# One encoder step: attention, pooling, squared-ReLU MLP, gated embedding, final norm

A Trainium2 kernel in raw Bass, and a series of changes to it. Each change is traced through the code, then its result is given.

The kernel streams 231 weight units through `raw`; the Scalar engine writes each half's high part to `w_hi`, the Vector engine the remainder to `w_lo`, and the Tensor engine forms three products per tile into four `acc` banks. `hi_done`, `lo_done`, `used` and `taken` order the loads, splits, products and bank readers, while the GpSimd engine does sums, pooling steps and probability scaling beside them. The mixer, output projection, MLP blocks and embedding gate follow one another, with activations kept feature-major in high and low parts of `T` = 320 token columns. RMS factors come from sums of squares over partitions, a Scalar root, and a Vector reciprocal with one Newton refinement, counted by `n_mm`, `n_var`, `n_std` and `n_r`. For the final norm the factors are computed per token in three columns, spread over all partitions into `s_ps`, multiplied into `h` and stored part by part.

## The inputs

The reference program's inputs, by name, type and shape:

~~~text
x_prompt: float32 [1, 256, 2048]
x_sample: float32 [1, 64, 2048]
cache_k: float32 [1, 1, 128, 4, 64]
cache_v: float32 [1, 1, 128, 4, 64]
state_pool: float32 [1, 1, 15, 1024]
p_prompt: float32 [1, 1, 256, 256]
p_sample: float32 [1, 1, 64, 256]
g_mix: float32 [1, 2048]
w_in: float32 [1, 2048, 6656]
attn_sinks: float32 [1, 16]
w_branch_a: float32 [1, 1024, 2048]
pool_group_w: float32 [1, 4, 256, 256]
pool_scale: float32 [1, 1024]
w_branch_b: float32 [1, 1024, 2048]
w_out: float32 [1, 2048, 2048]
g_mlp: float32 [1, 2048]
w_up: float32 [1, 2048, 8192]
w_down: float32 [1, 8192, 2048]
g_ple: float32 [1, 2048]
w_ple_gate: float32 [1, 2048, 2048]
w_ple_proj: float32 [1, 256, 2048]
g_ple_post: float32 [1, 2048]
g_final: float32 [2048]
~~~

## The kernel

This version passes the check below. Parts that the changes do not touch are left out, as marked.

~~~python
from contextlib import ExitStack, contextmanager
import concourse.bass as bass
from concourse import mybir
ALU = mybir.AluOpType
ACT = mybir.ActivationFunctionType
AX = mybir.AxisListType
F32 = mybir.dt.float32
F32R = mybir.dt.float32r
P = 128
D = 2048
SEQ, DEC = 256, 64
T = DEC + SEQ
CHUNK = 64
HD = 64
NH, NKV = 16, 4
FF = 4 * D
PLE = 256
POOL_W = (16, 8, 4, 2)
HIST = max(POOL_W) - 1
EPS = 1e-6
MASK = -1e30
KD = D // P
KA = KD // 2
KP = PLE // P
NPAIR = NKV * HD // P
QPP = KA // NPAIR
FB = 4
KF = FF // P // FB
TILES = 16
UNIT = TILES * P
HALF = UNIT // 2
RAW = 4
SPLIT = 4
BANKS = 4
AHEAD = 2
SPLIT_AFTER = (6, 12)
U_KV = 0
U_Q = U_KV + 2 * NPAIR
U_U = U_Q + KA
U_POOL = U_U + KA
U_MIX = U_POOL + 1
MIX = 6
U_OUT = U_MIX + KA * MIX
U_P0 = U_OUT + KD
U_MLP = U_P0 + 1
U_P1 = U_MLP + (FB - 1) * 2 * KF
U_LAST = U_P1 + 1
U_GATE = U_LAST + 2 * KF
UNITS = U_GATE + KD
C_U = U_U
C_POOL = U_POOL
C_MIX = C_POOL + KA
C_OUT = C_MIX + KA * 8
C_P0 = C_OUT + KD
C_MLP = C_P0 + KD // 2
C_P1 = C_MLP + (FB - 1) * 2 * KF
C_LAST = C_P1 + KD // 2
C_GATE = C_LAST + 2 * KF
assert RAW == 4 and not any(c % BANKS for c in (C_U, C_POOL, C_MIX, C_OUT, C_P0, C_MLP, C_P1, C_LAST, C_GATE))
KX = 3 * CHUNK + SEQ
NB = T // CHUNK
KEYS = 2 * CHUNK
def window(b):
    return 0 if b == 0 else CHUNK * (b + 1)
PL = 2 * HIST + T
PL_S, PL_P = HIST, 2 * HIST + DEC
GROUPS = [(b, p) for p in range(NPAIR) for b in range(NB)]
NG = len(GROUPS)
STEPS = NG + 3
U_STEP = U_Q + QPP
assert U_STEP + STEPS - 1 == U_POOL
DOUBLINGS = [POOL_W[c * P * len(POOL_W) // (KA * P)].bit_length() - 1 for c in range(KA)]
DOUBLED = [sum(DOUBLINGS[:c + 1]) for c in range(KA)]
@contextmanager
def fours(eng, first, end):
    with eng.Fori(0, (end - first) // 4, 1) as k:
        yield k * 4 + first
LAST_BLOCKS = (0, P, T - P)
LAST_NEW = (0, P, 2 * P)
NL = len(LAST_BLOCKS)
Y_PARTS = ((0, 2), (2, 6), (6, 11), (11, KD))
def small_ready(eng, used, full, u, n, o):
    if o % 4 == 3:
        eng.wait_ge(used, 2 * u + o // 4 + 1)
    else:
        eng.wait_ge(full, 6 * n + 3 * (o // 4) + o % 4 + 1)
def encoder_step(nc, x, cache_k, cache_v, hist, p_in, weights, gains, post_scale, sinks, alibi,
                 inv_count, ident_in, y, kv_prompt, kv_sample, pool_out):
    ctx = ExitStack()
    with ctx:
        def sb(name, cols, dt=F32, on=ctx):
            return on.enter_context(nc.sbuf_tensor(name, [P, cols], dt))
        def psum(name):
            return ctx.enter_context(nc.psum_tensor(name, [P, 512], F32))
        def sem(name):
            return ctx.enter_context(nc.semaphore(name))
# ... lines 97 to 106 left out
            bias = sb("bias", KA * KEYS, F32, early)
            prob = sb("prob", 3 * QPP * KEYS, F32, early)
            prob_t = sb("prob_t", 2 * QPP * P, F32, early)
            odd_sum = prob_t[:, 0:T]
            mx, neg, rs, es, rec = (sb(n, NG * QPP, F32, early) for n in ("mx", "neg", "rs", "es", "rec"))
        xb_hi, xb_lo = sb("xb_hi", KD * T, F32R), sb("xb_lo", KD * T, F32R)
        with ExitStack() as early:
            a_hi, a_lo = sb("a_hi", KA * T, F32R, early), sb("a_lo", KA * T, F32R, early)
            with ExitStack() as earlier:
                q = sb("q", 2 * KA * T, F32, earlier)
            b_hi, b_lo = sb("b_hi", KA * T, F32R, early), sb("b_lo", KA * T, F32R, early)
        e = sb("e", KD * T)
        p_raw = sb("p_raw", KP * T)
        p_hi, p_lo = sb("p_hi", KP * T, F32R), sb("p_lo", KP * T, F32R)
        e_sq = sb("e_sq", T)
        diag = sb("diag", NL * P)
        last_var, last_r = sb("last_var", NL), sb("last_r", NL)
        sb("unused", 4 * KA * T - KD * T - 3 * KP * T - T - NL * (P + 2))
        with ExitStack() as early:
            pline = sb("pline", 2 * PL, F32, early)
            pacc = sb("pacc", 2 * PL, F32, early)
            pfix = sb("pfix", HIST, F32, early)
            icnt = sb("icnt", len(POOL_W) * HIST, F32, early)
            hst = sb("hst", KA * HIST, F32, early)
            tail = sb("tail", KA * 2 * HIST, F32, early)
        sg = sb("sg", 4 * T)
        ple = sb("ple", T)
        re = sb("re", T)
        tv = sb("tv", 2 * T)
        sq = sb("sq", 2 * T)
        sumsq, esum = sb("sumsq", T), sb("esum", T)
        r = sb("r", T)
        ones, ident = sb("ones", P), sb("ident", P)
        g_all = sb("g_all", 5 * KD)
        G_MIX, G_MLP, G_PLE, G_POST, G_FIN = range(5)
        pscale = sb("pscale", KA)
        sink = sb("sink", KA)
        def gain(g, c):
            return g_all[:, bass.ds(g * KD + c, 1)]
        def tt(c):
            return bass.ds(c * T, T)
        def duo(t, parity):
            return t[:, parity * T:(parity + 1) * T]
        def x_square(c):
            return duo(tv if c & 2 else sq, c % 2)
# ... lines 152 to 157 left out
        used = sem("used")
        full = sem("full")
        taken = sem("taken")
        first_in = [sem(f"first_in{u}") for u in range(AHEAD)]
        x_in = [sem(f"x_in{i}") for i in range(4)]
        gains_in, const_in = sem("gains_in"), sem("const_in")
        kv_cache = sem("kv_cache")
        h_in = sem("h_in")
        p_loaded = sem("p_loaded")
        out_small = sem("out_small")
        y_out = sem("y_out")
        fill = sem("fill")
        xh, xl = sem("xh"), sem("xl")
        xs = sem("xs")
        xadd, xodd = sem("xadd"), sem("xodd")
        n_mm = sem("n_mm")
        n_var = sem("n_var")
        n_first = sem("n_first")
        n_std = sem("n_std")
        n_r = sem("n_r")
        v_tr, v_copy = sem("v_tr"), sem("v_copy")
        q_zero = sem("q_zero")
        line_a = sem("line_a")
        line_s = sem("line_s")
        dbl = sem("dbl")
        p_d = sem("p_d")
        ph, pl = sem("ph"), sem("pl")
        bh = sem("bh")
        at_qk = sem("at_qk")
        at_s = sem("at_s")
        at_c = sem("at_c")
# ... lines 189 to 192 left out
        at_t, at_tc = sem("at_t"), sem("at_tc")
        at_o = sem("at_o")
        at_h, at_l = sem("at_h"), sem("at_l")
        ms = sem("ms")
        mv = sem("mv")
        ml = sem("ml")
        fh, fl = sem("fh"), sem("fl")
        fs, fa = sem("fs"), sem("fa")
        hc = sem("hc")
        zero = sem("zero")
        eh, el = sem("eh"), sem("el")
        e_s, e_add = sem("e_s"), sem("e_add")
        uh, ul = sem("uh"), sem("ul")
        gs = sem("gs")
        gv = sem("gv")
        diag_done = sem("diag_done")
        spread = sem("spread")
        yv = sem("yv")
        CONSTS = 16 * 6
        block = ctx.enter_context(nc.Block())
        @block.sync
        def _(sp):
            def load(u, slot):
                nc.sync.dma_start(raw[:, slot * UNIT:(slot + 1) * UNIT],
                                  weights[bass.ds(u * P, P), :]).then_inc(raw_in[slot], 16)
            def load_half(u, half, done):
                cols = half * HALF
                nc.sync.dma_start(raw[:, u * UNIT + cols:u * UNIT + cols + HALF],
                                  weights[u * P:(u + 1) * P, cols:cols + HALF]).then_inc(done, 16)
            def load_x(i):
                part = slice(i * 4 * T, (i + 1) * 4 * T)
                nc.sync.dma_start(h[:, part], x[:, part]).then_inc(x_in[i], 16)
            nc.sync.dma_start(g_all[:, :], gains).then_inc(gains_in, 16)
            load_half(0, 0, first_in[0])
            load_x(0)
            load_x(1)
            load_half(0, 1, raw_in[0])
            load_x(2)
            load_x(3)
            load_half(1, 0, first_in[1])
            load_half(1, 1, raw_in[1])
            load(2, 2)
            for dst, src in ((pscale, post_scale), (sink, sinks), (icnt, inv_count), (ident, ident_in),
                             (hst, hist), (bias, alibi)):
                nc.sync.dma_start(dst[:, :], src).then_inc(const_in, 16)
            load(3, 3)
            with fours(sp, RAW, UNITS - UNITS % RAW) as u:
                for s in range(RAW):
                    sp.wait_ge(lo_done, 2 * u + (2 * s - 2 * RAW + 2))
                    load(u + s, s)
            for u in range(UNITS - UNITS % RAW, UNITS):
                sp.wait_ge(lo_done, 2 * (u - RAW) + 2)
                load(u, u % RAW)
        @block.gpsimd
        def _(pool):
            nc.gpsimd.memset(odd_sum, 0.0).then_inc(xodd, 1)
            for n in range(KD // 2):
                pool.wait_ge(xs, 2 * n + 2)
                pool.wait_ge(xodd, n + 1)
                nc.gpsimd.tensor_tensor(odd_sum, odd_sum, x_square(2 * n + 1), ALU.add).then_inc(xodd, 1)
            nc.gpsimd.memset(q[:, :], 0.0).then_inc(q_zero, 1)
            def probabilities(g):
                pool.wait_ge(at_r, g + 1)
                pg = prob[:, (g % 3) * QPP * KEYS:(g % 3 + 1) * QPP * KEYS].rearrange("p (c k) -> p c k", c=QPP)
                of = rec[:, g * QPP:(g + 1) * QPP].unsqueeze(2).broadcast_to([P, QPP, KEYS])
                nc.gpsimd.tensor_tensor(pg, pg, of, ALU.mult).then_inc(at_p, 1)
            for g in range(U_U - U_STEP - 1):
                probabilities(g)
            n = 0
            for c in range(KA):
                src = pline[:, (c % 2) * PL:(c % 2 + 1) * PL]
                pool.wait_ge(line_a, c + 1)
                pool.wait_ge(taken, C_U + c + 1)
                for k in range(DOUBLINGS[c]):
                    s = 1 << k
                    if k == 0 and c >= 2:
                        pool.wait_ge(p_d, 2 * c - 2)
                    if k == 1 and c:
                        pool.wait_ge(p_d, 2 * c)
                    dst = pacc[:, (n % 2) * PL:(n % 2 + 1) * PL]
                    if n:
                        pool.wait_ge(dbl, n)
                    nc.gpsimd.tensor_tensor(dst[:, 2 * s - 1:PL], src[:, 2 * s - 1:PL], src[:, s - 1:PL - s],
                                            ALU.add).then_inc(dbl, 1)
                    n += 1
                    src = dst
                if U_U - U_STEP - 1 + c < NG:
                    probabilities(U_U - U_STEP - 1 + c)
            for c in range(KD):
                pool.wait_ge(taken, (C_P0 if c < KD // 2 else C_P1 - KD // 2) + c + 1)
                if c:
                    pool.wait_ge(e_add, c)
                nc.gpsimd.tensor_tensor(e_sq[:, :], e[:, tt(c)], e[:, tt(c)], ALU.mult).then_inc(e_s, 1)
                pool.wait_ge(e_s, c + 1)
                nc.gpsimd.tensor_tensor(esum[:, :], esum[:, :], e_sq[:, :], ALU.add).then_inc(e_add, 1)
        @block.tensor
        def _(pe):
            def unit(u, parity, chunk, bank, depth, x_hi, x_lo, moving=None, ready=None, inner=False):
                for t in range(TILES):
                    o, k = divmod(t, depth)
                    half = t // 8
                    if t % 8 == 0:
                        pe.wait_ge(lo_done, 2 * u + (half + 1))
                    if k == 0 and not (isinstance(chunk, int) and chunk + o < BANKS):
                        pe.wait_ge(taken, chunk + (o - BANKS + 1))
                    if ready:
                        ready(o, k)
                    at = (2 * parity + half) * HALF + (t % 8) * P
                    out = acc[(bank + o) % BANKS][:, 0:T]
                    m = moving(o, k) if moving else k
                    nc.tensor.matmul(out, w_hi[:, at:at + P], x_hi[:, m * T:(m + 1) * T], start=k == 0, stop=False)
                    nc.tensor.matmul(out, w_hi[:, at:at + P], x_lo[:, m * T:(m + 1) * T], start=False, stop=False)
                    mm = nc.tensor.matmul(out, w_lo[:, at:at + P], x_hi[:, m * T:(m + 1) * T],
                                          start=False, stop=k == depth - 1)
                    if t % 8 == 7:
                        mm.then_inc(used, 1)
                    elif inner and k == depth - 1:
                        mm.then_inc(full, 1)
            def partition_sum(n, *sources):
                if n >= 2:
                    pe.wait_ge(n_var, n - 1)
                for i, src in enumerate(sources):
                    mm = nc.tensor.matmul(sums[n % 2][:, 0:T], ones[:, :], src,
                                          start=i == 0, stop=i == len(sources) - 1)
                mm.then_inc(n_mm, 1)
            def step(i):
                if 0 <= i - 3 < NG:
# ... lines 320 to 326 left out
                    for side in range(2):
                        at = (b * NPAIR + p) * P + side * HD
                        out = o_ps[side * HD:(side + 1) * HD, 0:QPP * CHUNK].rearrange("d (c t) -> d c t", c=QPP)
                        mm = nc.tensor.matmul(out, vt[:, at:at + HD], src[:, :, side, :], start=True, stop=True)
                    mm.then_inc(at_o, 1)
                if 0 <= i - 2 < NG:
                    g = i - 2
# ... lines 334 to 336 left out
                    for c in range(QPP):
                        at = ((g % 3) * QPP + c) * KEYS
                        mm = nc.tensor.transpose(t_ps[:, c * P:(c + 1) * P], prob[:, at:at + KEYS], ident[:, :])
                    mm.then_inc(at_t, 1)
                if i < NG:
                    b, p = GROUPS[i]
                    if i:
                        pe.wait_ge(at_s, i)
                    else:
                        pe.wait_ge(v_copy, 3)
                    if b == 0:
                        pe.wait_ge(taken, U_Q + (p + 1) * QPP)
                    kc = p * KX + window(b)
                    for c in range(QPP):
                        qc = ((p * QPP + c) * NB + b) * P
                        mm = nc.tensor.matmul(s_ps[:, c * KEYS:(c + 1) * KEYS], q[:, qc:qc + P],
                                              kx[:, kc:kc + KEYS], start=True, stop=True)
                    mm.then_inc(at_qk, 1)
            for u in range(U_KV, U_STEP):
                unit(u, u % 2, u, u % BANKS, KD, xa_hi, xa_lo,
                     ready=(lambda o, k: pe.wait_ge(xl, k + 1)) if u == 0 else None)
                if u == 2:
                    pe.wait_ge(xadd, KD // 2)
                    pe.wait_ge(xodd, KD // 2 + 1)
                    partition_sum(0, sumsq[:, :], odd_sum)
            pe.wait_ge(taken, U_Q)
            pe.wait_ge(kv_cache, 32)
            pe.wait_ge(const_in, CONSTS)
            for n in range(NB * NPAIR):
                b, p = divmod(n, NPAIR)
                at = p * KX + window(b)
                mm = nc.tensor.transpose((s_ps, t_ps, o_ps)[n // 4][:, (n % 4) * P:(n % 4 + 1) * P],
                                         vx[:, at:at + KEYS], ident[:, :])
                if n % 4 == 3 or n == NB * NPAIR - 1:
                    mm.then_inc(v_tr, 1)
            for u in range(U_STEP, U_POOL):
                unit(u, u % 2, u, u % BANKS, KD, xa_hi, xa_lo)
                step(u - U_STEP)
            unit(U_POOL, U_POOL % 2, C_POOL, 0, 2, d_hi, d_lo, moving=lambda o, k: o // 2 * 2 + k,
                 ready=lambda o, k: pe.wait_ge(pl, o // 2 * 2 + k + 1), inner=True)
            step(STEPS - 1)
            with pe.Fori(0, KA // 2, 1) as j:
# ... lines 379 to 385 left out
            with fours(pe, U_OUT, U_P0) as u:
                for s in range(4):
                    unit(u + s, (U_OUT + s) % 2, u + (s + C_OUT - U_OUT), s, KD, xb_hi, xb_lo,
                         ready=(lambda o, k: pe.wait_ge(ml, 2 + k + 1)) if s == 0 else None)
            def embed(u, chunk):
                unit(u, u % 2, chunk, 0, KP, p_hi, p_lo, moving=lambda o, k: k,
                     ready=lambda o, k: pe.wait_ge(el, k + 1), inner=True)
            embed(U_P0, C_P0)
            pe.wait_ge(fa, 2 + KD)
            partition_sum(1, sumsq[:, :])
            def up_down(u0, c0, n, at, between=None):
                with fours(pe, 0, KF) as i:
                    for s in range(4):
                        unit(i + u0 + s, (at + s) % 2, i + c0 + s, s, KD, xa_hi, xa_lo,
                             ready=(lambda o, k: pe.wait_ge(fl, k + 1)) if s == 0 else None)
                if between:
                    between()
                with fours(pe, 0, KF) as i:
                    for s in range(4):
                        unit(i + u0 + (KF + s), (at + s) % 2, i + c0 + (KF + s), s, KF, xb_hi, xb_lo,
                             ready=(lambda o, k: pe.wait_ge(ul, n + (2 + k + 1))) if s == 0 else None)
            with pe.Fori(0, FB - 1, 1) as b:
                up_down(b * (2 * KF) + U_MLP, b * (2 * KF) + C_MLP, b * KF, U_MLP)
            embed(U_P1, C_P1)
            def embedding_sum():
                pe.wait_ge(e_add, KD)
                partition_sum(2, esum[:, :])
            up_down(U_LAST, C_LAST, (FB - 1) * KF, U_LAST, embedding_sum)
            def gate(u, s, ready=None):
                unit(u + s, (U_GATE + s) % 2, u + (s + C_GATE - U_GATE), s, KD, xa_hi, xa_lo, ready=ready)
            for s in range(4):
                gate(U_GATE, s, (lambda o, k: pe.wait_ge(fl, KD + k + 1)) if s == 0 else None)
                if s == 0:
                    pe.wait_ge(fa, 2 + 2 * KD)
                    partition_sum(3, sumsq[:, :])
            with fours(pe, U_GATE + 4, UNITS) as u:
                for s in range(4):
                    gate(u, s)
            pe.wait_ge(fa, 2 + 3 * KD - 1)
            for i, at in enumerate(LAST_BLOCKS):
                mm = nc.tensor.matmul(m_ps[:, i:i + 1], sumsq[:, at:at + P], ones[:, 0:1], start=True, stop=True)
            mm.then_inc(n_mm, 1)
            pe.wait_ge(fs, 3 * KD)
            for i, at in enumerate(LAST_BLOCKS):
                last = (KD - 1) % 2 * T + at
                mm = nc.tensor.matmul(t_ps[:, i:i + 1], sq[:, last:last + P], ones[:, 0:1], start=True, stop=True)
            mm.then_inc(n_mm, 1)
            for i, at in enumerate(LAST_BLOCKS):
                pe.wait_ge(diag_done, i + 1)
                new = LAST_NEW[i]
                mm = nc.tensor.matmul(s_ps[:, new:at + P], ones[:, :], diag[:, i * P + new - at:(i + 1) * P],
                                      start=True, stop=True)
            mm.then_inc(spread, 1)
        @block.scalar
        def _(act):
            def split(u, at, halves=range(2)):
                slot = at % RAW
                for half in halves:
                    in_halves = isinstance(u, int) and u < AHEAD
                    if in_halves and half == 0:
                        act.wait_ge(first_in[u], 16)
                    elif half == 0 or in_halves:
                        act.wait_ge(raw_in[slot], rounds(u, at))
                    if not (isinstance(u, int) and u < AHEAD):
                        act.wait_ge(used, 2 * u + (half - SPLIT + 1))
                    dst = (2 * (at % 2) + half) * HALF
                    src = slot * UNIT + half * HALF
                    nc.scalar.activation(w_hi[:, dst:dst + HALF], raw[:, src:src + HALF],
                                         ACT.Copy).then_inc(hi_done, 1)
            def rounds(u, at):
                return 4 * u + (16 - 4 * (at % RAW))
            def ahead(u, at, halves=range(2)):
                split(u + AHEAD, at + AHEAD, halves)
            def root(n, var, out, cols=T):
                act.wait_ge(n_var, n + 1)
                nc.scalar.activation(out[:, 0:cols], var[:, 0:cols], ACT.Sqrt).then_inc(n_std, 1)
# ... lines 462 to 465 left out
            for c in range(KD):
                if c % 4 == 0:
                    act.wait_ge(x_in[c // 4], 16)
                nc.scalar.activation(xa_hi[:, tt(c)], h[:, tt(c)], ACT.Copy, scale=gain(G_MIX, c)).then_inc(xh, 1)
                if c == 7:
                    split(0, 0, [1])
            split(1, 1)
            for c in range(KD):
                if c >= 4:
                    act.wait_ge(*((xodd, c // 2) if c % 2 else (xadd, c // 2 - 1)))
                nc.scalar.activation(x_square(c), h[:, tt(c)], ACT.Square).then_inc(xs, 1)
                if c in SPLIT_AFTER:
# ... lines 478 to 521 left out
            def pool_high(c):
                act.wait_ge(p_d, 2 * c + 2)
                nc.scalar.activation(d_hi[:, tt(c)], duo(tv, c % 2), ACT.Copy).then_inc(ph, 1)
            for u in range(U_STEP, U_U):
                ahead(u, u)
# ... lines 527 to 570 left out
            nc.scalar.dma_start(p_raw[:, :], p_in).then_inc(p_loaded, 16)
            def finish(n, c, g, high, parity):
                square(n, parity)
                nc.scalar.activation(high[:, tt(c)], duo(tv, parity), ACT.Copy, scale=gain(g, c)).then_inc(fh, 1)
                nc.scalar.activation(h[:, tt(c)], duo(tv, parity), ACT.Copy).then_inc(hc, 1)
            def square(n, parity):
                act.wait_ge(fa, n + 1)
                nc.scalar.activation(duo(sq, parity), duo(tv, parity), ACT.Square).then_inc(fs, 1)
            def out_chunks(first, end):
                with fours(act, first, end) as i:
                    for s in range(4):
                        ahead(i + (U_OUT + s), U_OUT + s)
                        act.wait_ge(taken, i + (C_OUT + s + 1))
                        finish(i + s, i + s, G_MLP, xa_hi, s % 2)
# ... lines 585 to 591 left out
            def up(u0, c0, n, at):
                with fours(act, 0, KF) as i:
                    for s in range(4):
                        ahead(i + u0 + s, at + s)
                        act.wait_ge(taken, i + c0 + (s + 1))
                        act.wait_ge(ul, i + n + (s + 1))
                        nc.scalar.activation(duo(sq, s % 2), duo(tv, s % 2), ACT.Square)
                        nc.scalar.activation(xb_hi[:, bass.ds((i + s) * T, T)], duo(tv, s % 2),
                                             ACT.Square).then_inc(uh, 1)
# ... lines 601 to 608 left out
            def last_down(first, end):
                with fours(act, first, end) as i:
                    for s in range(4):
                        ahead(i + (U_LAST + KF + s), U_LAST + KF + s)
                        act.wait_ge(taken, i + (C_LAST + KF + s + 1))
                        finish(i + (KD + s), i + s, G_PLE, xa_hi, s % 2)
            last_down(0, 4)
            root(2, esum, re)
            last_down(4, KD)
            ahead(U_GATE, U_GATE)
            root(3, sumsq, r)
            def gate(n, parity):
                act.wait_ge(taken, n + (C_GATE + 1))
                nc.scalar.activation(duo(tv, parity), duo(tv, parity), ACT.Sigmoid).then_inc(gs, 1)
                if isinstance(n, int) and n == KD - 1:
                    nc.scalar.activation(sg[:, 0:1], ones[:, 0:1], ACT.Sqrt)
                act.wait_ge(gv, 3 * n + 3)
                square(n + 2 * KD, parity)
                nc.scalar.activation(h[:, tt(n)], duo(tv, parity), ACT.Copy, scale=gain(G_FIN, n)).then_inc(hc, 1)
            for c in range(4):
                if c:
                    ahead(U_GATE + c, U_GATE + c)
                gate(c, c % 2)
            with fours(act, 4, KD - 4) as i:
                for s in range(4):
                    ahead(i + (U_GATE + s), U_GATE + s)
                    gate(i + s, s % 2)
            for c in range(KD - 4, KD):
                if c < KD - AHEAD:
                    ahead(U_GATE + c, U_GATE + c)
                gate(c, c % 2)
            root(4, last_var, last_r, NL)
            for i, (a, z) in enumerate(Y_PARTS):
                act.wait_ge(yv, i + 1)
                nc.scalar.dma_start(y[:, a * T:z * T], h[:, a * T:z * T]).then_inc(y_out, 16)
            act.wait_ge(y_out, 16 * len(Y_PARTS))
        @block.vector
        def _(dve):
            def split(u, at, halves=range(2)):
                for half in halves:
                    dve.wait_ge(hi_done, 2 * u + (half + 1))
                    dst = (2 * (at % 2) + half) * HALF
                    src = (at % RAW) * UNIT + half * HALF
                    nc.vector.tensor_tensor(w_lo[:, dst:dst + HALF], raw[:, src:src + HALF],
                                            w_hi[:, dst:dst + HALF], ALU.subtract).then_inc(lo_done, 1)
            def ahead(u, at, halves=range(2)):
                split(u + AHEAD, at + AHEAD, halves)
            def factor(n, var, out, cols=T):
                inverse_root(n, var, out, cols)
                newton(n, var, out, cols)
            def inverse_root(n, var, out, cols=T):
                dve.wait_ge(n_mm, n + 1)
                mean = nc.vector.tensor_scalar(var[:, 0:cols], sums[n % 2][:, 0:cols], 1.0 / D, EPS, ALU.mult, ALU.add)
                if n == 4:
                    mean.then_inc(n_first, 1)
                    dve.wait_ge(n_first, 1)
                    dve.wait_ge(n_mm, n + 2)
                    mean = nc.vector.scalar_tensor_tensor(out=var[:, 0:cols], in0=t_ps[:, 0:cols], scalar=1.0 / D,
                                                          in1=var[:, 0:cols], op0=ALU.mult, op1=ALU.add)
                mean.then_inc(n_var, 1)
                dve.wait_ge(n_std, n + 1)
                nc.vector.reciprocal(out[:, 0:cols], out[:, 0:cols]).then_inc(n_r, 1)
            def newton(n, var, out, cols=T):
                v, f = var[:, 0:cols], out[:, 0:cols]
                dve.wait_ge(n_r, 4 * n + 1)
                nc.vector.tensor_tensor(v, v, f, ALU.mult).then_inc(n_r, 1)
                dve.wait_ge(n_r, 4 * n + 2)
                nc.vector.scalar_tensor_tensor(out=v, in0=v, scalar=-0.5, in1=f,
                                               op0=ALU.mult, op1=ALU.mult).then_inc(n_r, 1)
                dve.wait_ge(n_r, 4 * n + 3)
                nc.vector.scalar_tensor_tensor(out=f, in0=v, scalar=1.5, in1=f,
                                               op0=ALU.add, op1=ALU.mult).then_inc(n_r, 1)
                dve.wait_ge(n_r, 4 * n + 4)
            def clear_sum(n):
                nc.vector.memset(sumsq[:, :], 0.0).then_inc(zero, 1)
                dve.wait_ge(zero, n + 1)
            nc.vector.memset(ones[:, :], 1.0).then_inc(hc, 2)
            dve.wait_ge(hc, 2)
            nc.vector.memset(sumsq[:, :], 0.0).then_inc(fill, 1)
            nc.vector.memset(esum[:, :], 0.0).then_inc(ml, 2)
            dve.wait_ge(ml, 2)
            nc.vector.memset(pline[:, PL_P - HIST:PL_P], 0.0).then_inc(fa, 2)
            nc.vector.memset(pline[:, PL + PL_P - HIST:PL + PL_P], 0.0).then_inc(ul, 2)
            dve.wait_ge(fill, 1)
            dve.wait_ge(fa, 2)
            dve.wait_ge(ul, 2)
            split(0, 0, [0])
            for c in range(KD):
                dve.wait_ge(xh, c + 1)
                nc.vector.scalar_tensor_tensor(out=xa_lo[:, tt(c)], in0=h[:, tt(c)], scalar=gain(G_MIX, c),
                                               in1=xa_hi[:, tt(c)], op0=ALU.mult, op1=ALU.subtract).then_inc(xl, 1)
                if c == 7:
                    split(0, 0, [1])
# ... lines 702 to 714 left out
            for n, line in enumerate((kx, vx)):
                for p in range(NPAIR):
# ... lines 717 to 720 left out
                    nc.vector.tensor_tensor(line[:, at + 3 * CHUNK:at + KX], acc[u][:, DEC:T], r[:, DEC:T],
                                            ALU.mult).then_inc(taken, 1)
                    if u == 0:
                        ahead(2, 2, [1])
# ... lines 725 to 727 left out
            def queries(u):
                dve.wait_ge(used, 2 * u + 2)
                at = (u - U_Q) * 2 * T
                for side in range(2):
                    rows = slice(side * HD, (side + 1) * HD)
                    ins = nc.vector.tensor_tensor(
                        q[rows, at:at + 2 * T].rearrange("p (b s t) -> p b s t", b=NB, s=2)[:, :, side, :],
                        acc[u % BANKS][rows, 0:T].rearrange("p (b t) -> p b t", b=NB),
                        r[rows, :].rearrange("p (b t) -> p b t", b=NB), ALU.mult)
                ins.then_inc(taken, 1)
                ahead(u, u)
# ... lines 739 to 742 left out
            def link(ins):
                small[0] += 1
                ins.then_inc(at_c, 1)
                dve.wait_ge(at_c, small[0])
            def step(i):
# ... lines 748 to 762 left out
                if i < NG:
# ... lines 764 to 770 left out
                    nc.vector.scalar_tensor_tensor(
                        out=pg, in0=s_ps[:, :], scalar=HD ** -0.5,
                        in1=bias[:, p * QPP * KEYS:(p + 1) * QPP * KEYS], op0=ALU.mult, op1=ALU.add).then_inc(at_s, 1)
                    dve.wait_ge(at_s, i + 1)
                    if b == 1:
# ... lines 776 to 781 left out
            def pool_mean(c):
# ... lines 783 to 793 left out
                nc.vector.tensor_tensor(pfix[:, :], sums[:, PL_P:PL_P + HIST], icnt[:, g * HIST:(g + 1) * HIST],
                                        ALU.mult).then_inc(p_d, 1)
                dve.wait_ge(p_d, 2 * c + 1)
                nc.vector.tensor_tensor(out[:, DEC:DEC + HIST], pfix[:, :], line[:, PL_P:PL_P + HIST],
                                        ALU.subtract).then_inc(p_d, 1)
            def pool_low(c):
                dve.wait_ge(ph, c + 1)
                nc.vector.tensor_tensor(d_lo[:, tt(c)], duo(tv, c % 2), d_hi[:, tt(c)], ALU.subtract).then_inc(pl, 1)
            dve.wait_ge(const_in, CONSTS)
            for u in range(U_STEP, U_U):
                queries(u)
                step(u - U_STEP)
            for u in range(U_U, U_POOL):
# ... lines 807 to 812 left out
                nc.vector.tensor_tensor(line[:, PL_S:PL_S + DEC], ps[:, 0:DEC], r[:, 0:DEC], ALU.mult)
                nc.vector.tensor_tensor(line[:, PL_P:PL], ps[:, DEC:T], r[:, DEC:T], ALU.mult).then_inc(taken, 1)
                if c:
                    pool_mean(c - 1)
# ... lines 817 to 821 left out
            for c in range(KA):
# ... lines 823 to 830 left out
                nc.vector.scalar_tensor_tensor(out=b_lo[:, tt(c)], in0=acc[c % BANKS][:, 0:T],
                                               scalar=pscale[:, c:c + 1], in1=b_hi[:, tt(c)], op0=ALU.mult, op1=ALU.subtract).then_inc(taken, 1)
            ahead(U_POOL, U_POOL)
            step(STEPS - 1)
            with dve.Fori(0, KA // 2, 1) as jj:
                for g in range(2):
# ... lines 837 to 840 left out
                    for s in range(4):
                        dve.wait_ge(used, 2 * u + (2 * s + 2))
                        nc.vector.tensor_tensor(sg[:, tt(s)], acc[s][:, 0:T], r[:, :], ALU.mult).then_inc(taken, 1)
                        ahead(u + s, at + s)
                    for s in range(2):
                        dve.wait_ge(used, 2 * u + (2 * 4 + s + 1))
                        dve.wait_ge(ms, j * 4 + (s + 1))
                        nc.vector.tensor_tensor(sg[:, tt(s)], acc[s][:, 0:T], sg[:, tt(s)], ALU.mult).then_inc(taken, 1)
                    ahead(u + 4, at + 4)
                    for s in range(2):
                        dve.wait_ge(used, 2 * u + (2 * 5 + s + 1))
                        dve.wait_ge(ms, j * 4 + (2 + s + 1))
                        nc.vector.tensor_tensor(sg[:, tt(2 + s)], acc[2 + s][:, 0:T], sg[:, tt(2 + s)],
                                                ALU.mult).then_inc(taken, 1)
                        dve.wait_ge(taken, c0 + (6 + s + 1))
                        m = bass.ds((j * 2 + s) * T, T)
# ... lines 857 to 861 left out
            def residual(c, bank, out):
                nc.vector.tensor_tensor(out, h[:, tt(c)], acc[bank][:, 0:T], ALU.add).then_inc(taken, 1)
            def finish(n, c, g, high, low, parity):
                dve.wait_ge(fh, n + 1)
                nc.vector.scalar_tensor_tensor(out=low[:, tt(c)], in0=duo(tv, parity), scalar=gain(g, c),
                                               in1=high[:, tt(c)], op0=ALU.mult, op1=ALU.subtract).then_inc(fl, 1)
                add_square(n, parity)
            def add_square(n, parity):
                dve.wait_ge(fs, n + 1)
                dve.wait_ge(fa, n + 2)
                nc.vector.tensor_tensor(sumsq[:, :], sumsq[:, :], duo(sq, parity), ALU.add).then_inc(fa, 1)
            dve.wait_ge(h_in, 16)
            def out_chunks(first, end):
                with fours(dve, first, end) as i:
                    for s in range(4):
                        c = i + s
                        dve.wait_ge(used, 2 * i + (2 * (U_OUT + s) + 2))
                        dve.wait_ge(hc, c + 1)
                        residual(c, s, duo(tv, s % 2))
                        ahead(i + (U_OUT + s), U_OUT + s)
                        finish(c, c, G_MLP, xa_hi, xa_lo, s % 2)
# ... lines 883 to 887 left out
            def embed(u, n):
                for o in range(KD // 2):
                    small_ready(dve, used, full, u, 1 + n, o)
                    nc.vector.tensor_copy(e[:, tt(n * (KD // 2) + o)], acc[o % BANKS][:, 0:T]).then_inc(taken, 1)
                    if o % 4 == 3:
                        ahead(u, u, [o // 4])
# ... lines 894 to 896 left out
            def up(u0, c0, n, at):
                with fours(dve, 0, KF) as i:
                    for s in range(4):
                        dve.wait_ge(used, 2 * i + 2 * u0 + (2 * s + 2))
                        nc.vector.scalar_tensor_tensor(out=duo(tv, s % 2), in0=acc[s][:, 0:T], scalar=0.0,
                                                       in1=r[:, :], op0=ALU.max, op1=ALU.mult).then_inc(taken, 1)
                        ahead(i + u0 + s, at + s)
                        dve.wait_ge(uh, i + n + (s + 1))
                        m = bass.ds((i + s) * T, T)
                        nc.vector.tensor_tensor(xb_lo[:, m], duo(sq, s % 2), xb_hi[:, m], ALU.subtract).then_inc(ul, 1)
            with dve.Fori(0, FB - 1, 1) as b:
                up(b * (2 * KF) + U_MLP, b * (2 * KF) + C_MLP, b * KF, U_MLP)
# ... lines 909 to 916 left out
            def last_down(first, end):
                with fours(dve, first, end) as i:
                    for s in range(4):
                        dve.wait_ge(used, 2 * i + (2 * (U_LAST + KF + s) + 2))
                        dve.wait_ge(hc, i + (KD + s + 1))
                        residual(i + s, s, duo(tv, s % 2))
                        ahead(i + (U_LAST + KF + s), U_LAST + KF + s)
                        finish(i + (KD + s), i + s, G_PLE, xa_hi, xa_lo, s % 2)
# ... lines 925 to 931 left out
            clear_sum(2)
            def ple_chunk(n, bank, between=None):
                parity = bank % 2
                dve.wait_ge(hc, n + (2 * KD + 1))
                dve.wait_ge(used, 2 * n + (2 * U_GATE + 2))
                nc.vector.tensor_tensor(duo(tv, parity), acc[bank][:, 0:T], r[:, :], ALU.mult).then_inc(taken, 1)
                if between:
                    between()
                nc.vector.scalar_tensor_tensor(out=ple[:, :], in0=e[:, tt(n)], scalar=gain(G_POST, n), in1=re[:, :],
                                               op0=ALU.mult, op1=ALU.mult).then_inc(gv, 1)
                dve.wait_ge(gv, 3 * n + 1)
                dve.wait_ge(gs, n + 1)
                nc.vector.tensor_tensor(ple[:, :], ple[:, :], duo(tv, parity), ALU.mult).then_inc(gv, 1)
                dve.wait_ge(gv, 3 * n + 2)
                nc.vector.tensor_tensor(duo(tv, parity), h[:, tt(n)], ple[:, :], ALU.add).then_inc(gv, 1)
                if not (isinstance(n, int) and n == KD - 1):
                    add_square(n + 2 * KD, parity)
            for c in range(4):
                ple_chunk(c, c, (lambda: ahead(U_GATE + c, U_GATE + c)) if c else None)
            with fours(dve, 4, KD - 4) as i:
                for s in range(4):
                    ple_chunk(i + s, s, lambda: ahead(i + (U_GATE + s), U_GATE + s))
            for c in range(KD - 4, KD):
                ple_chunk(c, c % BANKS, (lambda: ahead(U_GATE + c, U_GATE + c)) if c < KD - AHEAD else None)
            factor(4, last_var, last_r, NL)
            for i in range(NL):
                nc.vector.tensor_scalar(diag[:, i * P:(i + 1) * P], ident[:, :], last_r[:, i:i + 1], None,
                                        ALU.mult).then_inc(diag_done, 1)
            dve.wait_ge(hc, 2 + 3 * KD)
            dve.wait_ge(spread, 1)
            for a, z in Y_PARTS:
                part = h[:, a * T:z * T].rearrange("p (c t) -> p c t", c=z - a)
                nc.vector.tensor_tensor(part, part, s_ps[:, 0:T].unsqueeze(1).broadcast_to([P, z - a, T]),
                                        ALU.mult).then_inc(yv, 1)
def _tiles(w, np):
    i, o = w.shape
    return w.reshape(i // P, P, o // P, P).transpose(2, 1, 0, 3)
def _units(w, np):
    t = _tiles(w, np)
    per = TILES // t.shape[2]
    n = t.shape[0] // per
    return t.reshape(n, per, P, t.shape[2], P).transpose(0, 2, 1, 3, 4).reshape(n, P, UNIT)
def kernel(**inputs):
# ... lines 975 to 1003 left out
    def feature_major(s, p):
        t = np.concatenate([s, p]).T
        return np.ascontiguousarray(t.reshape(-1, P, T).transpose(1, 0, 2)).reshape(P, -1)
    def cols(v):
        return v.reshape(-1, P).T
# ... lines 1009 to 1016 left out
    def cached(c):
        return c[0, 0].reshape(KEYS, NKV * HD)[CHUNK:].T
# ... lines 1019 to 1033 left out
    for name, v in arrays.items():
        v = np.ascontiguousarray(v)
        sent[f"in_{name}"] = v
        args[name] = nc.dram_tensor(f"in_{name}", v.shape, mybir.dt.from_np(v.dtype), kind="ExternalInput").ap()
    for name, shape in outs.items():
        args[name] = nc.dram_tensor(f"out_{name}", shape, F32, kind="ExternalOutput").ap()
    encoder_step(nc, **args)
    got = run_bass_kernel_spmd(nc, [sent], core_ids=[0]).results[0]
    yt = got["out_y"].reshape(P, KD, T).transpose(2, 1, 0).reshape(T, D)
    def rows(v):
        return v.T.reshape(1, 1, KEYS, NKV, HD)
    pool = got["out_pool_out"].reshape(P, KA, 2, HIST).transpose(2, 3, 1, 0).reshape(2, 1, 1, HIST, KA * P)
# ... lines 1046 to 1051 left out
~~~

## The check

Each version is built for the chip and then run in the instruction-level simulator with its race detector on. The run must end, and the outputs must be finite and agree with the reference within bounds. A version can fail by a data race (a PSUM bank conflict among them), a semaphore race, a deadlock, NaN or inf, wrong values, a read of memory that it has not written, or a refusal by the build. The simulator fills memory that was never written with NaN and refuses most reads of bytes that still belong to an earlier tile.

## Change 1, to the kernel above

~~~diff
--- before.py
+++ after.py
@@ -430,11 +430,11 @@
                 last = (KD - 1) % 2 * T + at
                 mm = nc.tensor.matmul(t_ps[:, i:i + 1], sq[:, last:last + P], ones[:, 0:1], start=True, stop=True)
             mm.then_inc(n_mm, 1)
+            pe.wait_ge(n_r, 4 * 5)
             for i, at in enumerate(LAST_BLOCKS):
-                pe.wait_ge(diag_done, i + 1)
                 new = LAST_NEW[i]
-                mm = nc.tensor.matmul(s_ps[:, new:at + P], ones[:, :], diag[:, i * P + new - at:(i + 1) * P],
-                                      start=True, stop=True)
+                mm = nc.tensor.matmul(s_ps[:, new:at + P], last_r[:, i:i + 1].broadcast_to([P, P]),
+                                      ident[:, new - at:P], start=True, stop=True)
             mm.then_inc(spread, 1)
         @block.scalar
         def _(act):
~~~

The change drops the PE waits on `diag_done` and spreads the last factors with a broadcast of `last_r` as stationary operand and a slice of `ident` as moving operand, after one wait on `n_r`. Two things are to be checked: whether `n_r` reaches `4 * 5` only once `last_r` is final, and whether each product puts the right token's factor in each `s_ps` column.

`inverse_root` raises `n_r` once, on the reciprocal, and `newton` raises it three times, each step behind `dve.wait_ge(n_r, 4 * n + 1)` and its successors. A factor takes four counts, so `factor(4, last_var, last_r, NL)` moves `n_r` from 16 to 20. The twentieth count sits on the instruction with `out=f`, where `f` is `last_r[:, 0:3]`. The value `4 * 5` is therefore met by the final write; the `diag` loop behind it only reads `last_r`.

Partition k of column i belongs to token at + k, because `sumsq[:, at:at + P]` and the matching `sq` slice are the stationary operands of the column sums. A matmul gives `lhsT.T @ rhs` (the Trainium skill, "TensorE: Matmul & The Clock Gate"). Every stationary column is `last_r[:, i]`, and moving column j selects partition new - at + j, so `s_ps` column new + j receives token new + j on all 128 rows.

With `at` 0, 128, 192 and `new` 0, 128, 256, the widths are 128, 128 and 64: all 320 columns once. The last product still raises `spread`.

Verdict: it passes the check.

Result: the version passed the check.

## Change 2, on top of change 1

~~~diff
--- before.py
+++ after.py
@@ -78,7 +78,8 @@
 LAST_BLOCKS = (0, P, T - P)
 LAST_NEW = (0, P, 2 * P)
 NL = len(LAST_BLOCKS)
-Y_PARTS = ((0, 2), (2, 6), (6, 11), (11, KD))
+Y_PARTS = ((0, 1), (1, 2), *((c, c + 2) for c in range(2, KD, 2)))
+WARM = 14
 def small_ready(eng, used, full, u, n, o):
     if o % 4 == 3:
         eng.wait_ge(used, 2 * u + o // 4 + 1)
@@ -119,9 +120,8 @@
         p_raw = sb("p_raw", KP * T)
         p_hi, p_lo = sb("p_hi", KP * T, F32R), sb("p_lo", KP * T, F32R)
         e_sq = sb("e_sq", T)
-        diag = sb("diag", NL * P)
         last_var, last_r = sb("last_var", NL), sb("last_r", NL)
-        sb("unused", 4 * KA * T - KD * T - 3 * KP * T - T - NL * (P + 2))
+        sb("unused", 4 * KA * T - KD * T - 3 * KP * T - T - NL * 2)
         with ExitStack() as early:
             pline = sb("pline", 2 * PL, F32, early)
             pacc = sb("pacc", 2 * PL, F32, early)
@@ -170,6 +170,7 @@
         xh, xl = sem("xh"), sem("xl")
         xs = sem("xs")
         xadd, xodd = sem("xadd"), sem("xodd")
+        cleared = sem("cleared")
         n_mm = sem("n_mm")
         n_var = sem("n_var")
         n_first = sem("n_first")
@@ -205,7 +206,6 @@
         uh, ul = sem("uh"), sem("ul")
         gs = sem("gs")
         gv = sem("gv")
-        diag_done = sem("diag_done")
         spread = sem("spread")
         yv = sem("yv")
         CONSTS = 16 * 6
@@ -352,6 +352,10 @@
                         mm = nc.tensor.matmul(s_ps[:, c * KEYS:(c + 1) * KEYS], q[:, qc:qc + P],
                                               kx[:, kc:kc + KEYS], start=True, stop=True)
                     mm.then_inc(at_qk, 1)
+            pe.wait_ge(cleared, 1)
+            for i in range(WARM):
+                nc.tensor.matmul((t_ps, o_ps)[i % 2][:, :], w_lo[:, HALF:HALF + P], w_lo[:, HALF:HALF + 4 * P],
+                                 start=True, stop=True)
             for u in range(U_KV, U_STEP):
                 unit(u, u % 2, u, u % BANKS, KD, xa_hi, xa_lo,
                      ready=(lambda o, k: pe.wait_ge(xl, k + 1)) if u == 0 else None)
@@ -425,11 +429,21 @@
             for i, at in enumerate(LAST_BLOCKS):
                 mm = nc.tensor.matmul(m_ps[:, i:i + 1], sumsq[:, at:at + P], ones[:, 0:1], start=True, stop=True)
             mm.then_inc(n_mm, 1)
+            for m in (P - 1, P // 2):
+                for i in range(3):
+                    nc.tensor.matmul((o_ps, t_ps)[i % 2][0:m, 0:T], w_hi[:, 0:m], xa_hi[:, 0:T], start=True, stop=True)
+            for i in range(3):
+                nc.tensor.matmul((o_ps, t_ps)[i % 2][:, 0:T], w_hi[:, 0:2 * P:2], xa_hi[:, 0:T], start=True, stop=True)
+            for i in range(4):
+                rows = slice(i % 2 * HD, (i % 2 + 1) * HD)
+                nc.tensor.matmul((o_ps, t_ps)[i % 2][:, 0:T], w_hi[rows, 0:P], xa_hi[rows, 0:T], start=True, stop=True)
             pe.wait_ge(fs, 3 * KD)
             for i, at in enumerate(LAST_BLOCKS):
                 last = (KD - 1) % 2 * T + at
                 mm = nc.tensor.matmul(t_ps[:, i:i + 1], sq[:, last:last + P], ones[:, 0:1], start=True, stop=True)
             mm.then_inc(n_mm, 1)
+            for i in range(5):
+                nc.tensor.matmul(o_ps[:, :], w_hi[:, 0:P], xa_hi[:, 0:4 * P], start=True, stop=True)
             pe.wait_ge(n_r, 4 * 5)
             for i, at in enumerate(LAST_BLOCKS):
                 new = LAST_NEW[i]
@@ -623,7 +637,8 @@
                 if isinstance(n, int) and n == KD - 1:
                     nc.scalar.activation(sg[:, 0:1], ones[:, 0:1], ACT.Sqrt)
                 act.wait_ge(gv, 3 * n + 3)
-                square(n + 2 * KD, parity)
+                if not (isinstance(n, int) and n == KD - 1):
+                    square(n + 2 * KD, parity)
                 nc.scalar.activation(h[:, tt(n)], duo(tv, parity), ACT.Copy, scale=gain(G_FIN, n)).then_inc(hc, 1)
             for c in range(4):
                 if c:
@@ -682,6 +697,7 @@
             def clear_sum(n):
                 nc.vector.memset(sumsq[:, :], 0.0).then_inc(zero, 1)
                 dve.wait_ge(zero, n + 1)
+            nc.vector.memset(d_lo[:, 0:4 * P].bitcast(F32), 0.0).then_inc(cleared, 1)
             nc.vector.memset(ones[:, :], 1.0).then_inc(hc, 2)
             dve.wait_ge(hc, 2)
             nc.vector.memset(sumsq[:, :], 0.0).then_inc(fill, 1)
@@ -944,7 +960,11 @@
                 nc.vector.tensor_tensor(ple[:, :], ple[:, :], duo(tv, parity), ALU.mult).then_inc(gv, 1)
                 dve.wait_ge(gv, 3 * n + 2)
                 nc.vector.tensor_tensor(duo(tv, parity), h[:, tt(n)], ple[:, :], ALU.add).then_inc(gv, 1)
-                if not (isinstance(n, int) and n == KD - 1):
+                if isinstance(n, int) and n == KD - 1:
+                    dve.wait_ge(gv, 3 * n + 3)
+                    nc.vector.tensor_tensor(duo(sq, parity), duo(tv, parity), duo(tv, parity),
+                                            ALU.mult).then_inc(fs, 1)
+                else:
                     add_square(n + 2 * KD, parity)
             for c in range(4):
                 ple_chunk(c, c, (lambda: ahead(U_GATE + c, U_GATE + c)) if c else None)
@@ -954,9 +974,6 @@
             for c in range(KD - 4, KD):
                 ple_chunk(c, c % BANKS, (lambda: ahead(U_GATE + c, U_GATE + c)) if c < KD - AHEAD else None)
             factor(4, last_var, last_r, NL)
-            for i in range(NL):
-                nc.vector.tensor_scalar(diag[:, i * P:(i + 1) * P], ident[:, :], last_r[:, i:i + 1], None,
-                                        ALU.mult).then_inc(diag_done, 1)
             dve.wait_ge(hc, 2 + 3 * KD)
             dve.wait_ge(spread, 1)
             for a, z in Y_PARTS:
~~~

The change removes `diag`, stores `y` in smaller parts, adds filler matmuls at both ends with a `d_lo` memset behind `cleared`, and moves the last square to the Vector engine. Two things are to be checked: whether `fs` reaches `3 * KD` only after the last square is in `sq`, and whether every `w_lo` column the `WARM` matmuls read is written before they start.

Scalar `square` adds one to `fs` per call: 16 for the output chunks, 16 for the last down projection, 15 in `gate`, making 47. For chunk 15 the Vector engine passes `dve.wait_ge(gv, 3 * n + 3)`, 48, writes `duo(sq, 1)` and adds the 48th. `pe.wait_ge(fs, 3 * KD)` needs 48, and the PE reads that half from column 320. This place holds.

The Vector engine's first instruction is the memset of `d_lo[:, 0:4 * P]`, which raises `cleared`. The PE's program opens with `pe.wait_ge(cleared, 1)` and then reads `w_lo[:, HALF:HALF + 4 * P]`, columns 1024 to 1535. `d_lo` is another tensor: unit `U_POOL` streams it against `w_hi`. Those `w_lo` columns are filled by the Vector engine's `split(0, 0, [1])`, behind `hi_done` 2 and eight `xh` counts, later in its program than the memset that raises `cleared`.

The first filler reads unwritten columns. That split is also unordered against these reads, but it stands eight products later. On a chip the filler results are overwritten, so only the check's rule is broken.

Verdict: it reads memory that it has not written, or goes out of bounds.

Result: the version read memory that it had not written, or went out of bounds.

~~~text
RuntimeError: Attempt to read data for sbuf tensor w_lo (id: 8) accessed memory that's uninitialized
~~~

## Change 3, on top of change 1

~~~diff
--- before.py
+++ after.py
@@ -78,7 +78,8 @@
 LAST_BLOCKS = (0, P, T - P)
 LAST_NEW = (0, P, 2 * P)
 NL = len(LAST_BLOCKS)
-Y_PARTS = ((0, 2), (2, 6), (6, 11), (11, KD))
+Y_PARTS = ((0, 1), (1, 2), *((c, c + 2) for c in range(2, KD, 2)))
+WARM = 14
 def small_ready(eng, used, full, u, n, o):
     if o % 4 == 3:
         eng.wait_ge(used, 2 * u + o // 4 + 1)
@@ -119,9 +120,8 @@
         p_raw = sb("p_raw", KP * T)
         p_hi, p_lo = sb("p_hi", KP * T, F32R), sb("p_lo", KP * T, F32R)
         e_sq = sb("e_sq", T)
-        diag = sb("diag", NL * P)
         last_var, last_r = sb("last_var", NL), sb("last_r", NL)
-        sb("unused", 4 * KA * T - KD * T - 3 * KP * T - T - NL * (P + 2))
+        sb("unused", 4 * KA * T - KD * T - 3 * KP * T - T - NL * 2)
         with ExitStack() as early:
             pline = sb("pline", 2 * PL, F32, early)
             pacc = sb("pacc", 2 * PL, F32, early)
@@ -170,6 +170,7 @@
         xh, xl = sem("xh"), sem("xl")
         xs = sem("xs")
         xadd, xodd = sem("xadd"), sem("xodd")
+        cleared = sem("cleared")
         n_mm = sem("n_mm")
         n_var = sem("n_var")
         n_first = sem("n_first")
@@ -205,7 +206,6 @@
         uh, ul = sem("uh"), sem("ul")
         gs = sem("gs")
         gv = sem("gv")
-        diag_done = sem("diag_done")
         spread = sem("spread")
         yv = sem("yv")
         CONSTS = 16 * 6
@@ -352,6 +352,10 @@
                         mm = nc.tensor.matmul(s_ps[:, c * KEYS:(c + 1) * KEYS], q[:, qc:qc + P],
                                               kx[:, kc:kc + KEYS], start=True, stop=True)
                     mm.then_inc(at_qk, 1)
+            pe.wait_ge(cleared, 1)
+            for i in range(WARM):
+                nc.tensor.matmul((t_ps, o_ps)[i % 2][:, :], w_lo[:, HALF:HALF + P], w_lo[:, HALF:HALF + 4 * P],
+                                 start=True, stop=True)
             for u in range(U_KV, U_STEP):
                 unit(u, u % 2, u, u % BANKS, KD, xa_hi, xa_lo,
                      ready=(lambda o, k: pe.wait_ge(xl, k + 1)) if u == 0 else None)
@@ -425,11 +429,21 @@
             for i, at in enumerate(LAST_BLOCKS):
                 mm = nc.tensor.matmul(m_ps[:, i:i + 1], sumsq[:, at:at + P], ones[:, 0:1], start=True, stop=True)
             mm.then_inc(n_mm, 1)
+            for m in (P - 1, P // 2):
+                for i in range(3):
+                    nc.tensor.matmul((o_ps, t_ps)[i % 2][0:m, 0:T], w_hi[:, 0:m], xa_hi[:, 0:T], start=True, stop=True)
+            for i in range(3):
+                nc.tensor.matmul((o_ps, t_ps)[i % 2][:, 0:T], w_hi[:, 0:2 * P:2], xa_hi[:, 0:T], start=True, stop=True)
+            for i in range(4):
+                rows = slice(i % 2 * HD, (i % 2 + 1) * HD)
+                nc.tensor.matmul((o_ps, t_ps)[i % 2][:, 0:T], w_hi[rows, 0:P], xa_hi[rows, 0:T], start=True, stop=True)
             pe.wait_ge(fs, 3 * KD)
             for i, at in enumerate(LAST_BLOCKS):
                 last = (KD - 1) % 2 * T + at
                 mm = nc.tensor.matmul(t_ps[:, i:i + 1], sq[:, last:last + P], ones[:, 0:1], start=True, stop=True)
             mm.then_inc(n_mm, 1)
+            for i in range(5):
+                nc.tensor.matmul(o_ps[:, :], w_hi[:, 0:P], xa_hi[:, 0:4 * P], start=True, stop=True)
             pe.wait_ge(n_r, 4 * 5)
             for i, at in enumerate(LAST_BLOCKS):
                 new = LAST_NEW[i]
@@ -623,7 +637,8 @@
                 if isinstance(n, int) and n == KD - 1:
                     nc.scalar.activation(sg[:, 0:1], ones[:, 0:1], ACT.Sqrt)
                 act.wait_ge(gv, 3 * n + 3)
-                square(n + 2 * KD, parity)
+                if not (isinstance(n, int) and n == KD - 1):
+                    square(n + 2 * KD, parity)
                 nc.scalar.activation(h[:, tt(n)], duo(tv, parity), ACT.Copy, scale=gain(G_FIN, n)).then_inc(hc, 1)
             for c in range(4):
                 if c:
@@ -682,6 +697,7 @@
             def clear_sum(n):
                 nc.vector.memset(sumsq[:, :], 0.0).then_inc(zero, 1)
                 dve.wait_ge(zero, n + 1)
+            nc.vector.memset(w_lo[:, HALF:HALF + 4 * P].bitcast(F32), 0.0).then_inc(cleared, 1)
             nc.vector.memset(ones[:, :], 1.0).then_inc(hc, 2)
             dve.wait_ge(hc, 2)
             nc.vector.memset(sumsq[:, :], 0.0).then_inc(fill, 1)
@@ -944,7 +960,11 @@
                 nc.vector.tensor_tensor(ple[:, :], ple[:, :], duo(tv, parity), ALU.mult).then_inc(gv, 1)
                 dve.wait_ge(gv, 3 * n + 2)
                 nc.vector.tensor_tensor(duo(tv, parity), h[:, tt(n)], ple[:, :], ALU.add).then_inc(gv, 1)
-                if not (isinstance(n, int) and n == KD - 1):
+                if isinstance(n, int) and n == KD - 1:
+                    dve.wait_ge(gv, 3 * n + 3)
+                    nc.vector.tensor_tensor(duo(sq, parity), duo(tv, parity), duo(tv, parity),
+                                            ALU.mult).then_inc(fs, 1)
+                else:
                     add_square(n + 2 * KD, parity)
             for c in range(4):
                 ple_chunk(c, c, (lambda: ahead(U_GATE + c, U_GATE + c)) if c else None)
@@ -954,9 +974,6 @@
             for c in range(KD - 4, KD):
                 ple_chunk(c, c % BANKS, (lambda: ahead(U_GATE + c, U_GATE + c)) if c < KD - AHEAD else None)
             factor(4, last_var, last_r, NL)
-            for i in range(NL):
-                nc.vector.tensor_scalar(diag[:, i * P:(i + 1) * P], ident[:, :], last_r[:, i:i + 1], None,
-                                        ALU.mult).then_inc(diag_done, 1)
             dve.wait_ge(hc, 2 + 3 * KD)
             dve.wait_ge(spread, 1)
             for a, z in Y_PARTS:
~~~

The change removes `diag`, stores `y` in smaller parts, moves the last square to the Vector engine, and adds filler matmuls, the `WARM` ones reading a part of `w_lo` zeroed behind `cleared`. Two things are to be checked: whether the `WARM` reads of `w_lo` are ordered before `split` next writes those columns, and whether the closing fillers leave `t_ps` intact for its readers.

The Vector engine's first instruction zeroes `w_lo` columns 1024 to 1535 and raises `cleared`, so the 14 `WARM` matmuls read written bytes. They carry no `then_inc`. The next writer is the Vector engine's `split(0, 0, [1])`, after `c == 7`: its `dst` is 1024 and it writes columns 1024 to 2047, covering everything the fillers read.

That split waits for `hi_done` 2, and the products before it wait for `xh` 1 to 8. The Scalar engine raises both. Its splits of unit 0 wait on `first_in[0]` and `raw_in[0]`, which are loads, and the `used` wait is skipped by `u < AHEAD`. `cleared` runs only from Vector to PE. The write is thus unordered after the fillers' reads: a data race. On a chip it would spoil only filler results in `t_ps` and `o_ps`, which later PE work overwrites.

The closing fillers touch `t_ps` before the last square's columns go in, and matmuls complete in program order (the Trainium skill, "TensorE: Matmul & The Clock Gate"); the final five write `o_ps` alone. That place holds.

Verdict: it fails with a data race.

Result: the version failed with a data race.

~~~text
RaceCondition: Single-core race (core 0)
WRITE(w_lo) without proper synchronization with prior op READ(w_lo) which is PE instruction #14, but this WRITE is only synchronized with PE instructions through #0.
Prior Instruction I-341 :  PE Matmult out=[dt.float32@o_ps_set:[[512, 128], [1, 512]]] in=[dt.float32r@w_lo_set+1024:[[4096, 128], [1, 512]], dt.float32r@w_lo_set+1024:[[4096, 128], [1, 128]]] start_tensor_calc=True stop_tensor_calc=True tile_size=(128, 128) tile_position=(0, 0) 
Current Instruction I-6215 : DVE TensorTensor wait:S[hi_done]>=2 out=[dt.float32r@w_lo_set+1024:[[4096, 128], [1, 1024]]] in=[dt.float32@raw_set+1024:[[8192, 128], [1, 1024]], dt.float32r@w_hi_set+1024:[[4096, 128], [1, 1024]]] op=AluOpType.subtract  update:S[lo_done]++1
~~~

## Change 4, to the kernel above

~~~diff
--- before.py
+++ after.py
@@ -170,6 +170,7 @@
         xh, xl = sem("xh"), sem("xl")
         xs = sem("xs")
         xadd, xodd = sem("xadd"), sem("xodd")
+        cleared = sem("cleared")
         n_mm = sem("n_mm")
         n_var = sem("n_var")
         n_first = sem("n_first")
@@ -623,7 +624,8 @@
                 if isinstance(n, int) and n == KD - 1:
                     nc.scalar.activation(sg[:, 0:1], ones[:, 0:1], ACT.Sqrt)
                 act.wait_ge(gv, 3 * n + 3)
-                square(n + 2 * KD, parity)
+                if not (isinstance(n, int) and n == KD - 1):
+                    square(n + 2 * KD, parity)
                 nc.scalar.activation(h[:, tt(n)], duo(tv, parity), ACT.Copy, scale=gain(G_FIN, n)).then_inc(hc, 1)
             for c in range(4):
                 if c:
~~~

The change declares a semaphore `cleared` and makes the Scalar engine's `gate` skip `square` for the last chunk, while still writing that chunk's scaled copy into `h`. Two things are to be checked: whether the scaled copy into `h` still waits for the finished `tv`, and whether `fs` still reaches the `3 * KD` that the Tensor engine awaits, with the last chunk's square in `sq`.

For chunk 15 `act.wait_ge(gv, 3 * n + 3)` stands outside the new condition and asks for 48. The Vector engine's third `gv` increment of that chunk sits on the add that writes `duo(tv, parity)` and reads `h[:, tt(n)]`. The scaled copy into `h` therefore still follows the finished `tv`. This place holds, and the declared `cleared` is not used.

`fs` rises once per `square`: 16 in the output chunks, 16 in the last down projection, and now 15 in `gate`, making 47. On the Vector side `ple_chunk` skips `add_square` for `n == KD - 1` and writes no square. `pe.wait_ge(fs, 3 * KD)` asks for 48 and parks the PE.

The sixth `n_mm` increment lies behind that wait, so `n_mm` stays at 5. `inverse_root(4, ...)` waits for `n + 2` = 6 before raising `n_var`, which stays at 4. `root(4, last_var, last_r, NL)` waits for 5 on the Scalar engine, with the stores of `y` behind it. The second half of `sq` would also hold chunk 13's square, but the PE stops before reading it. No engine can move.

Verdict: it deadlocks.

Result: the version deadlocked.

~~~text
DeadlockException: Deadlock detected!
simulate(): machine quiescent with 38 timeline(s) still parked — deadlock:
  core 0 I-4393: parked on DeviceAcquire { device: Engine { engine: PE, component: WAIT_STAGE }, role: OTHER, parts: DeviceParts { mask: 65535, mode: 0 } }
  core 0 I-4393: parked on SemWait { wait: SyncWait { sync_type: semaphore, id: 161, ant_name: Some("fs"), wait_mode: sem_ge_imm, wait_value: Some(48), wait_reg: None }, receive_overhead_ns: 29 }
  core 0 I-4394: parked on DeviceAcquire { device: Engine { engine: PE, component: WAIT_STAGE }, role: OTHER, parts: DeviceParts { mask: 65535, mode: 0 } }
  core 0 I-4395: parked on DeviceAcquire { device: Engine { engine: PE, component: WAIT_STAGE }, role: OTHER, parts: DeviceParts { mask: 65535, mode: 0 } }
[cut]
~~~
